# A change to a kernel

A Trainium2 kernel in raw Bass. Each change is traced through the code before it is run; then its result is given, and at the end why.

## The inputs

From the reference program:

~~~python
D_MODEL = 1024
BATCH = 1
SEQ = 256
DEPTH = 2
DEC_BATCH = 8
DEC_SEQ = 1
PAST_LEN = 1024
PAGE_SIZE = 128
N_MIXERS = 4
GROUP_WIDTH = D_MODEL // N_MIXERS
HEAD_DIM = 64
N_GROUP_HEADS = GROUP_WIDTH // HEAD_DIM
MIX_WIDTH = N_MIXERS * GROUP_WIDTH
D_FF = ((8 * D_MODEL // 3 + 127) // 128) * 128
ROPE_THETA = 500000.0
ROPE_DIM = HEAD_DIM // 4
DILATED_PATTERNS = ((128, 1), (512, 4), (2048, 16))
WINDOW_MAX = 2048
FOX_BLOCK = 128
FORGET_BIAS_MEAN = 3.0
GDN_CHUNK = 64
CONV_W = 4
GMLP_CHUNK = 128
NORM_EPS = 1e-6
PROJ_SIZES = (GROUP_WIDTH,) * 3 + (GROUP_WIDTH,) * 3 + (N_GROUP_HEADS,) + (GROUP_WIDTH,) * 4 + (N_GROUP_HEADS,) * 2 + (GROUP_WIDTH,) * 2
PROJ_WIDTH = sum(PROJ_SIZES)
kernel_name = 'hybrid_dilated_fox_gdn_gmlp_decoder_step'
~~~

The reference program's inputs, by name, type and shape:

~~~text
x_prompt: float32 [1, 256, 1024]
x_sample: float32 [8, 1, 1024]
cache_fox_k: float32 [80, 2, 128, 4, 64]
cache_fox_v: float32 [80, 2, 128, 4, 64]
cache_fox_logf: float32 [80, 2, 128, 4]
page_table: int32 [8, 8]
state_swa_k: float32 [8, 2, 1024, 4, 64]
state_swa_v: float32 [8, 2, 1024, 4, 64]
state_gdn_s: float32 [8, 2, 4, 64, 64]
state_gdn_conv: float32 [8, 2, 3, 768]
norm_g: float32 [2, 6, 1024]
w_in: float32 [2, 1024, 3084]
w_out: float32 [2, 1024, 1024]
out_norm_g: float32 [2, 4, 4, 64]
fox_bias: float32 [2, 4]
gdn_conv_w: float32 [2, 4, 768]
gdn_a_log: float32 [2, 4]
gdn_dt_bias: float32 [2, 4]
gmlp_ws: float32 [2, 4, 128, 128]
gmlp_bs: float32 [2, 4, 128]
gmlp_norm_g: float32 [2, 256]
ffn1_gate: float32 [2, 1024, 2816]
ffn1_up: float32 [2, 1024, 2816]
ffn1_down: float32 [2, 2816, 1024]
ffn2_gate: float32 [2, 1024, 2816]
ffn2_up: float32 [2, 1024, 2816]
ffn2_down: float32 [2, 2816, 1024]
~~~

## The kernel

This version passes the check below. Parts that the changes do not touch are left out, as marked.

~~~python
from contextlib import ExitStack
import numpy as np
import concourse.bass as bass
from concourse import mybir
F32 = mybir.dt.float32
F32R = mybir.dt.float32r
I32 = mybir.dt.int32
ALU = mybir.AluOpType
ACT = mybir.ActivationFunctionType
AX = mybir.AxisListType
RMAX = bass.bass_isa.ReduceOp.max
P = 128
D = 1024
KT = D // P
# ... lines 15 to 17 left out
N = L + B
DEPTH = 2
# ... lines 20 to 41 left out
def constants():
# ... lines 43 to 92 left out
    scale = np.ones((P, 1))
    scale[0:32] = HD ** -0.5
    put("q_scale", scale)
# ... lines 96 to 99 left out
PER = {
# ... lines 101 to 105 left out
    "mm_done1": 77, "n_hi": 24, "n_ready": 24, "o_att": 2, "o_hi": 8, "o_mm": 2, "o_turned": 8, "oc_in": 16,
    "oc_mm": 2, "oms": 4, "p_exp": 16, "p_state": 4, "p_turned": 6, "pa_taken": 13, "par_in": 48, "par_taken": 3, "par_turned": 2,
    "pd_taken": 12, "prod": 16, "ptr_act": 4, "ptr_dve": 2, "pv_mm": 4, "q_in0": 64, "q_in1": 64, "q_pre": 32, "qk_act": 1,
    "qk_dve": 1, "qk_n": 2, "qk_turned": 1, "qkt": 2, "regroup": 80, "rhs1": 1, "rms": 6, "rope": 2, "row_in": 112, "row_max": 2,
    "rows": 1, "s13": 4, "s_conv": 1, "s_conv_raw": 1, "s_exp": 4, "s_max": 4, "s_max_all": 4, "s_out": 1, "s_red": 16,
    "s_silu": 1, "s_state": 1, "s_state_out": 128, "scores": 2, "sg": 1, "sk_prod": 3, "silu": 44, "silu_z": 2, "sk": 2, "sk_mm": 2,
# ... lines 112 to 118 stand in the diff
    PH = ["gu1", "dn1", "wi", "wo", "gu2", "dn2"]
    PAIRS = dict(zip(PH, [GU_P, DN_P, WI_P, WO_P, GU_P, DN_P]))
    P0 = {n: sum(PAIRS[m] for m in PH[:k]) for k, n in enumerate(PH)}
    INC = {"gu1": 2, "dn1": 1, "wi": 2, "wo": 2, "gu2": 2, "dn2": 1}
    TOTAL = {n: PAIRS[n] * INC[n] - (1 if n == "wi" else 0) for n in PH}
    M0 = {n: sum(TOTAL[m] for m in PH[:k]) for k, n in enumerate(PH)}
    FULL = ((0, 1024), (1024, 2048))
    HALVES = {"gu1": FULL, "dn1": ((0, 768), (768, 1408)), "wi": FULL, "wi_last": ((0, 256), (256, 512)),
              "wo": FULL, "gu2": FULL, "dn2": ((0, 768), (768, 1408))}
    ctx = ExitStack()
    with ctx:
# ... lines 130 to 136 left out
        x = place("x", [P, KT, N])
# ... lines 138 to 140 left out
        gains = place("gains", [P, 2, 48])
# ... lines 142 to 161 left out
        whi = [place(f"whi{s}", [P, 2048], F32R) for s in range(2)]
# ... lines 163 to 185 left out
        yt = place("yt", [P, KT, N], at=k_at)
        sq8 = place("sq8", [P, KT, N], at=k_at + 4 * KT * N)
        v_at = here[0]
        vslot = place("vslot", [P, 2, NKT, GW + 1])
        nhi = place("nhi", [P, KT, N], F32R, at=v_at)
        nlo = place("nlo", [P, KT, N], F32R, at=v_at + 4 * KT * N)
# ... lines 192 to 214 left out
        r_pre = ptr[:, 2, 0:N]
# ... lines 216 to 229 left out
        ps = ctx.enter_context(nc.psum_tensor("ps", [P, 8, 512], F32))
# ... lines 231 to 245 left out
        def S(name):
            if name not in sems:
                sems[name] = ctx.enter_context(nc.semaphore(name))
            return sems[name]
        lay = [0]
        def V(name, n, ahead=0):
            return n + PER[name] * (lay[0] + ahead)
        def gain(of, e, t):
            return gains[:, of % 2, 8 * e + t:8 * e + t + 1]
        class Chain:
            def __init__(self, eng, name):
                self.eng, self.name, self.n = eng, name, 0
            def __call__(self, ins):
                ins.then_inc(S(self.name), 1)
                self.n += 1
# ... lines 261 to 266 stand in the diff
            @blk.sync
            def _(sp):
                sp.dma_start(const[:, 0:P], io["const"][:, 0:P]).then_inc(S("id_in"), 16)
                for a in range(NT):
                    sp.dma_start(xin[:, a, :], io["x_prompt"][0, a * P:(a + 1) * P, :]).then_inc(S("x_in"), 16)
                sp.dma_start(xin[0:B, 2, :], io["x_sample"].rearrange("b t d -> (b t) d")).then_inc(S("x_in"), 16)
# ... lines 273 to 275 left out
                for l in range(DEPTH):
                    lay[0] = l
                    def load(name, s, pair, dst, src):
                        if not (isinstance(pair, int) and pair == 0 and l == 0):
                            sp.wait_ge(S(f"w_lo{s}"), V(f"w_lo{s}", 2 * pair))
                        sp.dma_start(dst, src).then_inc(S(f"w_raw{s}"), 16)
                    def wide(s, pair, w, j):
                        load("", s, pair, kt_view(raw[s][:, :], 8),
                             w.rearrange("(k p) m -> p k m", p=P)[:, :, bass.ds(j * 256, 256)])
# ... lines 285 to 288 left out
                    def dn(k, j):
                        base = P0[f"dn{k}"]
                        v = io[f"ffn{k}_down"][l].rearrange("(k p) m -> p k m", p=P)
                        for s in range(2):
                            load("", s, base + j, kt_view(raw[s][:, 0:1408], 11), v[:, 11 * s:11 * s + 11, bass.ds(j * P, P)])
# ... lines 294 to 308 left out
                    for dst, src, n in ((param12[:, 0:4], io["fox_bias"], 4), (param12[:, 4:8], io["gdn_dt_bias"], 4),
                                        (a_log[:, :], io["gdn_a_log"], 4), (gv[:, :], io["gmlp_norm_g"], GW)):
                        sp.dma_start(dst, bc(src[l], n)).then_inc(S("row_in"), 16)
# ... lines 312 to 322 left out
                    def pages(first, n):
                        for k in range(n):
                            page = sp.value_load(ptab[0:1, bass.ds(first + k, 1)], min_val=0, max_val=io["n_pool"] - 1)
                            sp.dma_start(d_logf[bass.ds(first + k, 1)], io["cache_fox_logf"][bass.ds(page, 1), l].rearrange("o p h -> o (p h)")).then_inc(S("logf_pre"), 16)
# ... lines 327 to 331 left out
                    with sp.Fori(0, DN_P) as j:
                        dn(1, j)
                        pages(j * 3 + 4 * (GU_P - 1), 3)
                    with sp.Fori(0, WI_P - 1) as j:
                        for s in range(2):
                            load("", s, P0["wi"] + j, kt_view(raw[s][:, :], 8),
                                 io["w_in"][l].rearrange("(k p) m -> p k m", p=P)[:, :, bass.ds(j * 512 + s * 256, 256)])
# ... lines 339 to 342 left out
                    sp.wait_ge(S("n_ready"), V("n_ready", 16))
                    sp.dma_start(otok[0:B * NPG, 0, 0:512], d_logf).then_inc(S("logf_in"), 16)
                    page_of = {}
                    def read_pages(b):
                        for g in range(NPG):
                            page_of[b, g] = sp.value_load(ptab[0:1, bass.ds(b * NPG + g, 1)], min_val=0, max_val=io["n_pool"] - 1)
                    def window(dst, i, b, src, sem):
                        a = io[src][b, l].rearrange("r h d -> r (h d)")
# ... lines 351 to 353 left out
                    def keys(b):
# ... lines 355 to 358 left out
                        for g in range(NPG):
                            sp.dma_start(kslot[:, i, g, :], io["cache_fox_k"][bass.ds(page_of[b, g], 1), l].rearrange("o p h d -> p (o h d)")).then_inc(S(f"k_in{i}"), 16)
                        window(kslot, i, b, "state_swa_k", S(f"k_in{i}"))
                    def vals(b):
# ... lines 363 to 365 left out
                        for g in range(NPG):
                            sp.dma_start(vslot[:, i, g, 0:GW], io["cache_fox_v"][bass.ds(page_of[b, g], 1), l].rearrange("o p h d -> p (o h d)")).then_inc(S(f"v_in{i}"), 16)
# ... lines 368 to 467 left out
                    if l + 1 < DEPTH:
# ... lines 469 to 471 left out
                    with sp.Fori(0, DN_P) as j:
                        dn(2, j)
# ... lines 474 to 479 left out
                sp.wait_ge(S("stored"), 288 * DEPTH)
            @blk.scalar
            def _(act):
                ch = Chain(act, "act_ch")
                for l in range(DEPTH):
                    lay[0] = l
                    last = lambda n: {"wi": "wi_last"}.get(n, n)
                    def hi(n, j, s, special=None, ahead=0):
                        pair = P0[n] + j
                        act.wait_ge(S(f"w_raw{s}"), V(f"w_raw{s}", 16 * (pair + 1), ahead))
                        done = M0[n] + INC[n] * j
                        if not (isinstance(done, int) and done == 0 and l + ahead == 0):
                            act.wait_ge(S(f"mm_done{s}"), V(f"mm_done{s}", done, ahead))
                        for a, b in HALVES[special or n]:
                            act.activation(whi[s][:, a:b], raw[s][:, a:b], ACT.Copy).then_inc(S(f"w_hi{s}"), 1)
                    def hi_first(n, i, ahead=0):
                        act.wait_ge(S("w_raw1"), V("w_raw1", 16 * (P0[n] + 1), ahead))
                        if M0[n] or l + ahead:
                            act.wait_ge(S("mm_done1"), V("mm_done1", M0[n], ahead))
                        act.activation(columns(whi[1], i), columns(raw[1], i), ACT.Copy).then_inc(S("w_hi1"), 1)
                    def gu_step(k, j, nxt, first=False):
                        n = f"gu{k}"
                        if first:
                            hi(*nxt, 0)
                        for f in range(2):
                            act.wait_ge(S("gate_taken"), V("gate_taken", 22 * (k - 1) + 2 * j + f + 3))
                            act.activation(s_t[:, f, :], s_t[:, f, :], ACT.Silu).then_inc(S("silu"), 1)
                        if not first:
                            hi(*nxt, 0)
                        for f in range(2):
                            act.wait_ge(S("h_full"), V("h_full", 22 * (k - 1) + 2 * j + f + 1))
# ... lines 511 to 522 stand in the diff
                            if nxt[m]:
                                hi(*nxt[m], 0, ahead=ahead * m)
# ... lines 525 to 533 stand in the diff
                    def branch_end(e, bank, nxt, ahead=0):
# ... lines 535 to 546 stand in the diff
                        act.preload_act_table_set("natural_log_exp_and_others")
# ... lines 548 to 555 stand in the diff
                        pre(0)
                        hi("gu1", 0, 0)
                        for i in range(2):
                            hi_first("gu1", i)
                        act.wait_ge(S("const_in"), 48)
                    rms_of(0)
# ... lines 562 to 573 left out
                    def wi_step(j, nxt):
                        hi("wi", j + 1, 0, special=nxt)
                        hi("wi", j + 1, 1, special=nxt)
# ... lines 577 to 579 left out
                    for g in range(7):
# ... lines 581 to 584 left out
                        act.activation(tok[:, 0, 512 * g:512 * g + w], ps[:, bk, c0:c0 + w], ACT.Copy).then_inc(S("tok_act"), 1)
                        act.wait_ge(S("turned"), V("turned", 3 * g + 3))
                        act.activation(smp[:, 512 * g:512 * g + w], ps[0:B, bk + 2, c0:c0 + w], ACT.Copy).then_inc(S("tok_act"), 1)
# ... lines 588 to 590 left out
                    ch(act.activation(gate_t[:, :, :], gate_t[:, :, :], ACT.Exp, scale=-1.0))
# ... lines 592 to 597 left out
                    def softmax(m):
                        act.wait_ge(S("row_max"), V("row_max", m + 1))
                        for h in range(H):
                            for t in range(NT):
                                sl = slice(0, P) if t == 0 else slice(P, 3 * P)
                                act.activation(smx[:, h, sl], (smx if m else ps)[:, h, sl], ACT.Exp, scale=1.0 if m else HD ** -0.5, bias=small[:, 32 + 4 * t + h:33 + 4 * t + h],
                                               accum_out=small[:, 40 + 4 * t + h:41 + 4 * t + h]).then_inc(S("p_exp"), 1)
                    def probs_out(m):
                        for i, k in enumerate((0, 2)):
                            act.wait_ge(S("p_turned"), V("p_turned", 3 * m + k + 1))
                            act.activation(ptr[:, k, :], ps[:, k, :], ACT.Copy).then_inc(S("ptr_act"), 1)
# ... lines 609 to 622 left out
                    act.activation(ck[:, 0, 0:512], ps[:, 4, :], ACT.Copy).then_inc(S("ck_act"), 1)
                    act.activation(ck[:, 0, 512:896], ps[:, 5, 0:384], ACT.Copy).then_inc(S("ck_act"), 1)
# ... lines 625 to 632 left out
                    act.activation(small[0:64, 0:1], small[0:64, 0:1], ACT.Exp, scale=-0.5).then_inc(S("mix_r"), 1)
                    act.wait_ge(S("qk_turned"), V("qk_turned", 1))
                    act.activation(qkT[:, :, 0:P], ps[:, 4, :].rearrange("p (t n) -> p t n", t=4), ACT.Copy).then_inc(S("qk_act"), 1)
# ... lines 636 to 640 left out
                    act.activation(small[:, 8:24], small[:, 8:24], ACT.Exp, scale=-0.5).then_inc(S("mix_r"), 1)
                    act.wait_ge(S("mix_ss"), V("mix_ss", 3))
                    ch(act.activation(small[:, 24:27], small[:, 24:27], ACT.Ln, bias=C("eps"), scale=1.0 / GW))
                    act.activation(small[:, 24:27], small[:, 24:27], ACT.Exp, scale=-0.5).then_inc(S("mix_r"), 1)
                    act.wait_ge(S("kq_turned"), V("kq_turned", 1))
                    act.activation(kqT[:, 0:2, :, 0:P], ps[:, 4, :].rearrange("p (k a n) -> p k a n", k=2, a=2), ACT.Copy).then_inc(S("kq_act"), 1)
                    act.activation(kqT[:, 2, :, 0:P], ps[:, 5, 0:256].rearrange("p (a n) -> p a n", a=2), ACT.Copy).then_inc(S("kq_act"), 1)
                    sample_exp(1)
                    act.wait_ge(S("tt_turned"), V("tt_turned", 2))
                    for t in range(NT):
                        act.activation(tm[:, t, :], ps[:, 4 + t, :], ACT.Copy).then_inc(S("tm_act"), 1)
# ... lines 652 to 656 left out
                    for t in range(NT):
                        for k, h in enumerate((0, 1, 2, 3, 4, 5, 6, 7, 12, 13, 14, 15)):
                            ins = act.activation(sqt[:, 512 * t + 64 * (k % 8):512 * t + 64 * (k % 8) + 64] if k < 8 else ptr[:, 2, 256 * t + 64 * (k - 8):256 * t + 64 * (k - 8) + 64],
                                                 otok[:, t, h * HD:(h + 1) * HD], ACT.Square, accum_out=small[:, 64 + 16 * t + h:65 + 16 * t + h])
                    ch(ins)
                    for h in range(H):
                        ins = act.activation(sqt[0:B, h * HD:(h + 1) * HD], smp_o[:, 768 + h * HD:768 + (h + 1) * HD], ACT.Square, accum_out=small[0:B, 108 + h:109 + h])
# ... lines 664 to 666 left out
                    for k, r in enumerate(parts):
                        ins = act.activation(r, r, ACT.Ln, bias=C("eps", B if k == 2 else P), scale=1.0 / HD)
                    ch(ins)
                    for r in parts:
                        ins = act.activation(r, r, ACT.Exp, scale=-0.5)
# ... lines 672 to 675 left out
                    ch(act.activation(o_ss[:, :, 8:12], o_ss[:, :, 8:12], ACT.Ln, bias=C("eps"), scale=1.0 / HD))
                    act.activation(o_ss[:, :, 8:12], o_ss[:, :, 8:12], ACT.Exp, scale=-0.5).then_inc(S("mix_r"), 1)
# ... lines 678 to 680 left out
                    ch(act.activation(small[0:B, 104:108], small[0:B, 104:108], ACT.Ln, bias=C("eps", B), scale=1.0 / HD))
                    act.activation(small[0:B, 104:108], small[0:B, 104:108], ACT.Exp, scale=-0.5).then_inc(S("mix_r"), 1)
                    act.wait_ge(S("mix_ss"), V("mix_ss", 6))
                    ch(act.activation(small[0:B, 96:104], small[0:B, 96:104], ACT.Ln, bias=C("eps", B), scale=1.0 / HD))
                    act.activation(small[0:B, 96:104], small[0:B, 96:104], ACT.Exp, scale=-0.5).then_inc(S("mix_r"), 1)
                    hi("wo", 0, 1)
                    for t in range(KT):
                        act.wait_ge(S("o_turned"), V("o_turned", t + 1))
                        act.activation(nhi[:, t, :], ps[:, t, 0:N], ACT.Copy).then_inc(S("o_hi"), 1)
                    for j in range(WO_P):
                        nxt = ("wo", 1) if j == 0 else ("gu2", 0)
                        for s in range(2):
# ... lines 693 to 699 stand in the diff
                    branch_end(3, 3, ("gu2", 0))
                    pre(4)
                    rms_of(4)
                    gu_step(2, 0, ("gu2", 1), first=True)
                    with act.Fori(1, GU_P - 1) as j:
                        gu_step(2, j, ("gu2", j + 1))
# ... lines 706 to 709 left out
                    more = l + 1 < DEPTH
                    dn_pair(2, DN_P // 2 - 1, [("dn2", DN_P - 1), ("gu1", 0) if more else None], ahead=1)
                    if more:
                        act.wait_ge(S("gain_taken"), l + 2)
                        pre(0, ahead=1)
                for t in range(KT):
                    act.wait_ge(S("y_turned"), t + 1)
                    act.activation(xin[:, 0:2, t * P:(t + 1) * P], ps[:, t % 4, 0:L].rearrange("p (a n) -> p a n", a=2), ACT.Copy).then_inc(S("y_taken"), 1)
                    act.activation(xin[0:B, 2, t * P:(t + 1) * P], ps[0:B, t % 4, L:L + P], ACT.Copy).then_inc(S("y_taken"), 1)
            @blk.gpsimd
            def _(pool):
# ... lines 721 to 725 left out
                for l in range(DEPTH):
                    lay[0] = l
                    tt_ = pool.tensor_tensor
                    def sumsq(e):
                        pool.wait_ge(S("sq"), V("sq", 8 * e + 2))
                        ch(tt_(ss_acc[:, :], sq8[:, 0, :], sq8[:, 1, :], ALU.add))
                        tiles = KT - e % 2
                        for t in range(2, tiles):
                            pool.wait_ge(S("sq"), V("sq", 8 * e + t + 1))
                            ins = tt_(ss_acc[:, :], ss_acc[:, :], sq8[:, t, :], ALU.add)
# ... lines 736 to 746 left out
                    pool.wait_ge(S("x_new"), V("x_new", 16))
                    pool.wait_ge(S("sq"), V("sq", 24))
# ... lines 749 to 764 left out
                    ch(tt_(cv[:, 4, :], cv[:, 4, :], cv[:, 5, :], ALU.add))
                    ch(tt_(cv[:, 4, :], cv[:, 4, :], cv[:, 6, :], ALU.add))
                    tt_(acc, acc, cv[:, 4, :], ALU.add).then_inc(S("s_conv_raw"), 1)
# ... lines 768 to 808 left out
            def _(dve):
                ch = Chain(dve, "dve_ch")
                for l in range(DEPTH):
                    lay[0] = l
                    tt2, ts, stt, red = dve.tensor_tensor, dve.tensor_scalar, dve.scalar_tensor_tensor, dve.tensor_reduce
                    def lo(n, j, s, special=None, ahead=0):
                        for i, (a, b) in enumerate(HALVES[special or n]):
                            dve.wait_ge(S(f"w_hi{s}"), V(f"w_hi{s}", 2 * (P0[n] + j) + i + 1, ahead))
                            tt2(wlo[s][:, a:b], raw[s][:, a:b], whi[s][:, a:b].bitcast(F32), ALU.subtract).then_inc(S(f"w_lo{s}"), 1)
                    def lo_first(n, i, ahead=0):
                        dve.wait_ge(S("w_hi1"), V("w_hi1", 2 * P0[n] + i + 1, ahead))
                        tt2(columns(wlo[1], i), columns(raw[1], i), columns(whi[1], i).bitcast(F32), ALU.subtract).then_inc(S("w_lo1"), 1)
                    def gu_step(k, j, nxt):
                        n = f"gu{k}"
                        for f in range(2):
                            dve.wait_ge(S("mm_done0"), V("mm_done0", M0[n] + 2 * j + f + 1))
                            tt2(s_t[:, f, :], ps[:, f, 0:N], r_pre, ALU.mult).then_inc(S("gate_taken"), 1)
                        lo(*nxt, 0)
                        for f in range(2):
                            dve.wait_ge(S("mm_done1"), V("mm_done1", M0[n] + 2 * j + f + 1))
                            tt2(h_t[:, f, :], ps[:, 2 + f, 0:N], r_pre, ALU.mult).then_inc(S("up_taken"), 1)
# ... lines 830 to 832 left out
                            dve.wait_ge(S("h_hi"), V("h_hi", 22 * (k - 1) + 2 * j + f + 1))
                            at = bass.ds(2 * j + f, 1)
                            tt2(hlo[:, at, :].rearrange("p o n -> p (o n)"), h_t[:, f, :],
                                hhi[:, at, :].rearrange("p o n -> p (o n)").bitcast(F32), ALU.subtract).then_inc(S("h_ready"), 1)
                        lo(*nxt, 1)
                    def rsqrt_of(e):
# ... lines 839 to 850 stand in the diff
                    def next_lo(e, t):
                        if e < 5:
                            lo_n(e + 1, t)
                        elif l + 1 < DEPTH:
                            lo_n(0, t, ahead=1)
# ... lines 856 to 862 stand in the diff
                        got = ps[:, 6, L + B:L + B + 48].rearrange("p (e t) -> p e t", e=6)
                        dve.tensor_copy(g[:, 0:5:2, :], got[:, 0:5:2, :])
                        dve.tensor_copy(g[:, 3, :], got[:, 3, :])
                        ts(g[:, 1:6:4, :], got[:, 1:6:4, :], 0.5, None, ALU.mult).then_inc(S("gain_taken"), 1)
                        dve.wait_ge(S("gain_taken"), of + 1)
                    if l == 0:
# ... lines 869 to 872 left out
                        for t in range(KT):
                            dve.wait_ge(S("x_turned"), t + 1)
                            dve.tensor_copy(x[:, t, :], ps[:, t, 0:N]).then_inc(S("x_new"), 1)
                            if t:
                                lo_n(0, t - 1)
                        lo_n(0, KT - 1)
# ... lines 879 to 903 left out
                    def wi_step(j, nxt):
                        for i in range(2):
                            dve.wait_ge(S("mm_done0"), V("mm_done0", M0["wi"] + 2 * j + i + 1))
                            tt2(proj[:, bass.ds(4 * j + i, 1), :].rearrange("p o n -> p (o n)"), ps[:, i, 0:N], r_pre, ALU.mult).then_inc(S("pa_taken"), 1)
                        lo("wi", j + 1, 0, special=nxt)
                        for i in range(2):
                            dve.wait_ge(S("mm_done1"), V("mm_done1", M0["wi"] + 2 * j + i + 1))
                            tt2(proj[:, bass.ds(4 * j + 2 + i, 1), :].rearrange("p o n -> p (o n)"), ps[:, 2 + i, 0:N], r_pre, ALU.mult).then_inc(S("pd_taken"), 1)
                        lo("wi", j + 1, 1, special=nxt)
# ... lines 913 to 916 left out
                    tt2(proj[:, NPT - 1, :], ps[:, 0, 0:N], r_pre, ALU.mult).then_inc(S("pa_taken"), 1)
# ... lines 918 to 931 left out
                    ch(tt2(gate_in[:, :, :], gate_in[:, :, :], param12[:, :].unsqueeze(1).broadcast_to([P, 3, 12]), ALU.add))
                    tt2(gate_in[:, :, :], gate_in[:, :, :], C("sign").unsqueeze(1).broadcast_to([P, 3, 12]), ALU.mult).then_inc(S("gate_dve"), 1)
                    def rope(src, parts, t, cos, sin, w):
                        a, b = src[..., 0:8], src[..., 8:16]
# ... lines 936 to 938 left out
                        if t:
                            for u in range(t):
# ... lines 941 to 946 left out
                                tt2(aa, tmp[0][:, u], tmp[1][:, u], ALU.subtract)
                                ins = tt2(bb, tmp[2][:, u], tmp[3][:, u], ALU.add)
                                if u < t - 1:
                                    ch(ins)
                        else:
# ... lines 952 to 955 left out
                            tt2(a, tmp[0], tmp[1], ALU.subtract)
                            ins = tt2(b, tmp[2], tmp[3], ALU.add)
# ... lines 958 to 962 left out
                    ch(stt(gate[:, :, :], gate_in[:, :, :], 0.0, gate_t[:, :, :], ALU.max, ALU.add))
# ... lines 964 to 969 left out
                    def conv(t):
                        src = proj[:, CT0 + t, :]
                        ch(ts(conv_t[:, t, :], src[:, 0:L], cwt[:, t, 3:4], None, ALU.mult))
                        for k in (1, 2, 3):
                            ins = stt(conv_t[:, t, k:L], src[:, 0:L - k], cwt[:, t, 3 - k:4 - k], conv_t[:, t, k:L], ALU.mult, ALU.add)
# ... lines 975 to 987 left out
                    tt2(eg[:, 2, :].rearrange("p (t k) -> p t k", t=2), tot, cg, ALU.subtract).then_inc(S("cum_sb"), 1)
# ... lines 989 to 1029 left out
                    def sample_add(b):
                        i, u = b % 2, 2 * (b // 2 % 2) + b % 2
                        dve.wait_ge(S("prod"), V("prod", 2 * b + 1))
                        red(s13[:, u, 0:NPG, :], four_(kslot[:, i, 0:NPG, :]), AX.X, ALU.add).then_inc(S("s_red"), 1)
                        dve.wait_ge(S("prod"), V("prod", 2 * b + 2))
                        red(s13[:, u, FOX_PG:FOX_PG + CACHE_T, :], four_(kslot[:, i, NPG:NKT, :]), AX.X, ALU.add).then_inc(S("s_red"), 1)
# ... lines 1036 to 1053 left out
                    def sample_shift(j):
# ... lines 1055 to 1059 left out
                        tt2(two[:, :, FOX_PG:NPAGE, :], two[:, :, FOX_PG:NPAGE, :],
                            pmax_all[:, :, 1, :].unsqueeze(2).broadcast_to([P, 2, SWA_PG, H]), ALU.subtract).then_inc(S("s13"), 1)
                    def sample_out(j):
# ... lines 1063 to 1066 left out
                        stt(oms[:, j, :], ps[0:OROWS, 7, 0:GW], den, C("head_block", OROWS), ALU.mult, ALU.mult).then_inc(S("oms"), 1)
# ... lines 1068 to 1089 left out
                    red(small[0:64, 0:1], cv[0:64, 7, :], AX.X, ALU.add).then_inc(S("mix_ss"), 1)
# ... lines 1091 to 1114 left out
                    red(small[0:B, 26:27], kb2[0:B, 0:GW], AX.X, ALU.add).then_inc(S("mix_ss"), 1)
# ... lines 1116 to 1146 left out
                    stt(smp[:, VD:VD + GW], smp[:, VD:VD + GW], small[0:B, 26:27], gv[0:B, :], ALU.mult, ALU.mult).then_inc(S("gmlp_v"), 1)
# ... lines 1148 to 1170 left out
                    tt2(h8(tt[:, :, :]), wide("ident"), h8(tt[:, :, :]), ALU.subtract).then_inc(S("tt0"), 1)
                    sample_add(4)
                    eb = small[:, 120:121]
                    def state_sum(k):
                        dve.wait_ge(S("sk_prod"), V("sk_prod", 2 * k + 1))
                        red(sk_r[:, :], skp[:, :, :].rearrange("p k v -> p v k"), AX.X, ALU.add).then_inc(S("sk"), 1)
# ... lines 1177 to 1181 left out
                    def state_new():
                        dve.wait_ge(S("sk_prod"), V("sk_prod", 2))
                        stt(state[:, :, :], state[:, :, :], eb, skp[:, :, :], ALU.mult, ALU.subtract).then_inc(S("s_state"), 1)
# ... lines 1185 to 1190 left out
                    for k, b in enumerate(LEVELS):
# ... lines 1192 to 1197 left out
                        for t in range(NT):
# ... lines 1199 to 1203 left out
                            tt2(part(tt[:, t, :], 1), part(tt[:, t, :], 1), part(ps[:, 3 * t + 2, :], 1), ALU.subtract).then_inc(S(f"lev{t}"), 1)
# ... lines 1205 to 1217 left out
                    tt2(kb_n[:, 0, :], ck[:, 1, COFF + 2 * GW:COFF + 3 * GW], kb_n[:, 0, :], ALU.subtract).then_inc(S("rhs1"), 1)
# ... lines 1219 to 1226 left out
                    def square_c(t):
                        ch(tt2(kb_n[:, 0, :], cs[:, t], cs[:, t], ALU.mult))
                        return red(ss_c[:, t], kb_n[:, 0, :].rearrange("p (h d) -> p h d", h=H), AX.X, ALU.add)
                    ch(square_c(0))
                    dve.wait_ge(S("oc_mm"), V("oc_mm", 2))
                    ch(tt2(otok[:, 1, 512:768], kb_n[:, 1, :], ps[:, 1, 0:GW], ALU.add))
                    square_c(1).then_inc(S("mix_ss"), 1)
                    for h in range(H):
                        p0 = 64 * (h % 2)
                        sl = st_s[p0:p0 + 64, h // 2, :]
                        stt(sl, sl, eg[p0:p0 + 64, 1, 4 + h:5 + h], ps[p0:p0 + 64, 2, 64 * (h // 2):64 * (h // 2) + 64], ALU.mult, ALU.add).then_inc(S("p_state"), 1)
# ... lines 1238 to 1241 left out
                    def smp_square(a, b):
                        ch(tt2(sqt[0:B, a:b], smp_o[:, a:b], smp_o[:, a:b], ALU.mult))
                        red(small[0:B, 96 + a // HD:96 + b // HD], sqt[0:B, a:b].rearrange("p (h d) -> p h d", d=HD), AX.X, ALU.add).then_inc(S("mix_ss"), 1)
# ... lines 1245 to 1254 left out
                    ch(tt2(smp_o[:, 0:512], smp_o[:, 0:512], ps[0:B, 5, :], ALU.add))
# ... lines 1256 to 1260 left out
                    for t in range(KT):
                        dve.wait_ge(S("o_hi"), V("o_hi", t + 1))
                        tt2(nlo[:, t, :], ps[:, t, 0:N], nhi[:, t, :].bitcast(F32), ALU.subtract).then_inc(S("mix_ready"), 1)
# ... lines 1264 to 1266 left out
                    lo("gu2", 0, 0)
                    lo_first("gu2", 0)
                    post(3)
                    lo_first("gu2", 1)
                    rsqrt_of(4)
                    with dve.Fori(0, GU_P - 1) as j:
                        gu_step(2, j, ("gu2", j + 1))
                    gu_step(2, GU_P - 1, ("dn2", 0))
                    if l + 1 < DEPTH:
# ... lines 1276 to 1279 left out
                    if l + 1 < DEPTH:
                        lo("gu1", 0, 0, ahead=1)
                        lo_first("gu1", 0, ahead=1)
                    post(5)
                    if l + 1 < DEPTH:
                        lo_first("gu1", 1, ahead=1)
            @blk.tensor
            def _(pe):
                for l in range(DEPTH):
                    lay[0] = l
                    mm, tr = pe.matmul, pe.transpose
                    def three(out, s, woff, hi_, lo_, first, last):
                        wh, wl = whi[s][:, woff:woff + P], wlo[s][:, woff:woff + P]
                        mm(out, wh, hi_, start=first, stop=False)
                        mm(out, wh, lo_, start=False, stop=False)
                        return mm(out, wl, hi_, start=False, stop=last)
                    def split_ready(n, j, s, part):
                        pe.wait_ge(S(f"w_lo{s}"), V(f"w_lo{s}", 2 * (P0[n] + j) + part + 1))
                    def wide_chunk(n, j, s, banks, free):
                        for i in range(2):
                            free(i)
                            for k in range(KT):
                                if i == 0 and k in (0, 4):
                                    split_ready(n, j, s, k // 4)
                                ins = three(ps[:, banks[i], 0:N], s, k * 256 + i * P, nhi[:, k, :], nlo[:, k, :], k == 0, k == KT - 1)
                            ins.then_inc(S(f"mm_done{s}"), 1)
                    def by_tile(n, sem, base):
                        for k in range(KT):
# ... lines 1308 to 1310 left out
                            for i in range(2):
                                ins = three(ps[:, i, 0:N], 0, k * 256 + i * P, nhi[:, k, :], nlo[:, k, :], k == 0, k == KT - 1)
                                if k == KT - 1:
                                    ins.then_inc(S("mm_done0"), 1)
                    def keep_busy(n):
# ... lines 1316 to 1322 stand in the diff
                            for s, i in ((0, 0), (0, 1), (1, 0)):
                                if (s, i) == (0, 0) and k in (0, 4):
                                    split_ready(n, 0, 0, k // 4)
                                if s == 1 and k == 0:
                                    split_ready(n, 0, 1, 0)
                                ins = three(ps[:, 2 * s + i, 0:N], s, k * 256 + i * P, nhi[:, k, :], nlo[:, k, :], k == 0, k == KT - 1)
                                if k == KT - 1:
# ... lines 1330 to 1332 left out
                        for k in range(KT):
                            ins = three(ps[:, 3, 0:N], 1, k * 256 + P, nhi[:, k, :], nlo[:, k, :], k == 0, k == KT - 1)
# ... lines 1335 to 1339 left out
                    def dn_pair(k, q):
                        n, e = f"dn{k}", {1: 1, 2: 5}[k]
                        for m in range(2):
                            j = 2 * q + m
                            pe.wait_ge(S("sq"), V("sq", 8 * e + j - 1))
# ... lines 1345 to 1351 left out
                    def ss(e):
                        pe.wait_ge(S("ss_acc"), V("ss_acc", e + 1))
                        ins = mm(ps[:, 7, 0:N], C("mean"), ss_acc[:, :], start=True, stop=e % 2 == 0)
                        if e % 2:
                            pe.wait_ge(S("sq"), V("sq", 8 * (e + 1)))
                            ins = mm(ps[:, 7, 0:N], C("mean"), sq8[:, KT - 1, :], start=False, stop=True)
# ... lines 1358 to 1361 left out
                    if l == 0:
# ... lines 1363 to 1365 left out
                        for t in range(KT):
# ... lines 1367 to 1398 left out
                    for s in range(2):
                        for k in range(4):
# ... lines 1401 to 1403 left out
                            ins = three(ps[:, 0, 0:N], s, k * P, nhi[:, t, :], nlo[:, t, :], t == 0, t == KT - 1)
# ... lines 1405 to 1424 left out
                    mm(dec, C("after"), lfs, start=True, stop=False)
                    v3 = lambda ap: ap.rearrange("p (q g) -> p q g", g=NPG)
                    for s in range(1, NPG):
                        mm(v3(dec)[:, :, 0:NPG - s], ones, v3(lfs)[:, :, s:NPG], start=False, stop=False, skip_group_check=True)
# ... lines 1429 to 1446 left out
                    mm(ps[:, 5, 20:24], ones, gate[:, 1, 4:8], start=True, stop=True).then_inc(S("gate_mm"), 1)
                    pe.wait_ge(S("lf_sb"), V("lf_sb", 2))
                    mm(dec, C("ones", B), own_lf, start=False, stop=True).then_inc(S("dec_mm"), 1)
# ... lines 1450 to 1493 left out
                    def spread_max(j):
                        pe.wait_ge(S("max_diag"), V("max_diag", j + 1))
                        mm(ps[:, 7, 384:400], C("ones", 16), top[:, 0:16], start=True, stop=True).then_inc(S("s_max_all"), 1)
# ... lines 1497 to 1573 left out
                    def state_mm(k):
                        pe.wait_ge(S("sk"), V("sk", k + 1))
                        mm(ps[:, 6, 0:HD], C("same_state"), sk_r[:, :], start=True, stop=True).then_inc(S("sk_mm"), 1)
# ... lines 1577 to 1655 left out
                    def free_y(j, s):
                        return lambda i: pe.wait_ge(S("sq"), V("sq", 24 + 4 * j + 2 * s + i - 3)) if j else None
# ... lines 1658 to 1672 left out
                for t in range(KT):
                    pe.wait_ge(S("x_new"), 8 + PER["x_new"] * DEPTH - KT + t + 1)
# ... lines 1675 to 1709 left out
~~~

## The check

Each version is built for the chip and then run in the instruction-level simulator with its race detector on. The run must end, and the outputs must be finite and agree with the reference within bounds. A version can fail by a data race, a semaphore race, a deadlock, NaN or inf, wrong values, a read of memory that it has not written, or a refusal by the build. The simulator fills memory that was never written with NaN and refuses most reads of bytes that still belong to an earlier tile.

## Change 1, to the kernel above

~~~diff
--- before.py
+++ after.py
@@ -112,7 +112,7 @@
     "slot_ones": 2, "slot_zero": 4, "so": 1, "so_mm": 2, "sq": 48, "ss": 6, "ss_acc": 6, "st": 1, "state_in": 288, "stored": 288,
     "tm_act": 2, "tok_act": 14, "tok_dve": 7, "tt0": 1, "tt_turned": 2, "turned": 21, "up_taken": 44, "v_in0": 704, "v_in1": 704,
     "v_n": 1, "v_new": 1, "v_own": 1, "vn": 2, "vn_mm": 2, "w_hi0": 94, "w_hi1": 94, "w_lo0": 94, "w_lo1": 94, "w_raw0": 752, "w_raw1": 752,
-    "x_new": 24, "y_copied": 24, "y_mm0": 6, "y_mm1": 6, "ys0": 6, "ys1": 6, "z_mm0": 6, "z_mm1": 6,
+    "scaled": 24, "x_kept": 24, "x_new": 24, "y_copied": 24, "y_mm0": 6, "y_mm1": 6, "ys0": 6, "ys1": 6, "z_mm0": 6, "z_mm1": 6,
 }
 def build(nc, io):
     GU_P, DN_P, WI_P, WO_P = FT // 2, KT, 7, 2
@@ -261,6 +261,8 @@
                 self.eng.wait_ge(S(self.name), self.n)
         def kt_view(ap, k):
             return ap.rearrange("p (k m) -> p k m", k=k)
+        def x_bank(t):
+            return ps[:, (4, 6, 5)[t % 3], 0:N]
         def columns(w, i):
             return kt_view(w[:, :], KT)[:, :, i * P:(i + 1) * P]
         with nc.Block() as blk:
@@ -511,12 +513,13 @@
                             act.activation(hhi[:, bass.ds(2 * j + f, 1), :].rearrange("p o n -> p (o n)"),
                                            h_t[:, f, :], ACT.Copy).then_inc(S("h_hi"), 1)
                         hi(*nxt, 1)
-                    def copy_y(t, bank):
-                        act.activation(yt[:, bass.ds(t, 1), :].rearrange("p o n -> p (o n)"), ps[:, bank, 0:N], ACT.Copy).then_inc(S("y_copied"), 1)
+                    def copy_y(e, t, bank):
+                        g = gains[:, l % 2, bass.ds(8 * e + t, 1)]
+                        act.activation(yt[:, bass.ds(t, 1), :].rearrange("p o n -> p (o n)"), ps[:, bank, 0:N], ACT.Copy, scale=g).then_inc(S("y_copied"), 1)
                     def square_y(t, bank):
                         act.activation(sq8[:, bass.ds(t, 1), :].rearrange("p o n -> p (o n)"), ps[:, bank, 0:N], ACT.Square).then_inc(S("sq"), 1)
                     def dn_pair(k, q, nxt, ahead=0):
-                        n = f"dn{k}"
+                        n, e = f"dn{k}", {1: 1, 2: 5}[k]
                         for m in range(2):
                             j = 2 * q + m
                             at_end = m == 1 and isinstance(q, int)
@@ -525,9 +528,9 @@
                             act.wait_ge(S("mm_done1"), V("mm_done1", M0[n] + j + 1))
                             if at_end:
                                 square_y(j, 4 + m)
-                                branch_end({1: 1, 2: 5}[k], 4 + m, nxt[m], ahead)
+                                branch_end(e, 4 + m, nxt[m], ahead)
                             else:
-                                copy_y(j, 4 + m)
+                                copy_y(e, j, 4 + m)
                                 square_y(j, 4 + m)
                                 if nxt[m]:
                                     hi(*nxt[m], 1, ahead=ahead * m)
@@ -535,12 +538,12 @@
                         if nxt:
                             hi_first(nxt[0], 0, ahead)
                         rms_of(e)
-                        copy_y(KT - 1, bank)
+                        copy_y(e, KT - 1, bank)
                         if nxt:
                             hi_first(nxt[0], 1, ahead)
                     def rms_of(e):
                         act.wait_ge(S("ss"), V("ss", e + 1))
-                        r = ps[:, 6, 0:N] if e % 2 else r_pre
+                        r = ps[:, 7, 0:N] if e % 2 else r_pre
                         ch(act.activation(r, ps[:, 7, 0:N], ACT.Ln, bias=C("eps")))
                         act.activation(r, r, ACT.Exp, scale=-0.5).then_inc(S("rms"), 1)
                     def load_table():
@@ -548,8 +551,12 @@
                     def pre(e, ahead=0):
                         for t in range(KT):
                             act.wait_ge(S("x_new"), V("x_new", 8 * (e // 2) + t + 1, ahead))
-                            act.activation(nhi[:, t, :], x[:, t, :], ACT.Copy, scale=gain(l + ahead, e, t)).then_inc(S("n_hi"), 1)
-                            act.activation(sq8[:, t, :], x[:, t, :], ACT.Square).then_inc(S("sq"), 1)
+                            at_start = e == 0 and l + ahead == 0
+                            src = x[:, t, :] if at_start else x_bank(t)
+                            act.activation(nhi[:, t, :], src, ACT.Copy, scale=gain(l + ahead, e, t)).then_inc(S("n_hi"), 1)
+                            act.activation(sq8[:, t, :], src, ACT.Square).then_inc(S("sq"), 1)
+                            if not at_start:
+                                act.activation(x[:, t, :], src, ACT.Copy).then_inc(S("x_kept"), 1)
                     if l == 0:
                         act.sem_inc(S("gate_taken"), 2)
                         act.wait_ge(S("gain_taken"), 1)
@@ -693,7 +700,7 @@
                             for i in range(2):
                                 act.wait_ge(S(f"mm_done{s}"), V(f"mm_done{s}", M0["wo"] + 2 * j + i + 1))
                                 if (j, s, i) != (WO_P - 1, 1, 1):
-                                    copy_y(4 * j + 2 * s + i, 2 * s + i)
+                                    copy_y(3, 4 * j + 2 * s + i, 2 * s + i)
                                 square_y(4 * j + 2 * s + i, 2 * s + i)
                             if (j, s) != (WO_P - 1, 1):
                                 hi(*nxt, s)
@@ -839,12 +846,22 @@
                         dve.wait_ge(S("rms"), V("rms", e + 1))
                     def post(e):
                         rsqrt_of(e)
+                        b = 8 * (e // 2)
+                        to_x = e == 5 and l + 1 == DEPTH
+                        def scaled(t):
+                            if t in (0, 2):
+                                dve.wait_ge(S("y_copied"), V("y_copied", b + (KT if t else KT - 1)))
+                            if t >= 3 and not to_x:
+                                dve.wait_ge(S("x_kept"), V("x_kept", b + t - 2))
+                            tt2(x_bank(t), yt[:, t, :], ps[:, 7, 0:N], ALU.mult).then_inc(S("scaled"), 1)
+                        if l or e > 1:
+                            dve.wait_ge(S("x_kept"), V("x_kept", b))
+                        scaled(0)
                         for t in range(KT):
-                            if t in (0, KT - 1):
-                                dve.wait_ge(S("y_copied"), V("y_copied", 8 * (e // 2) + (KT if t else KT - 1)))
-                            u = ps[:, (4, 7)[t % 2], 0:N]
-                            ch(stt(u, yt[:, t, :], gain(l, e, t), ps[:, 6, 0:N], ALU.mult, ALU.mult))
-                            tt2(x[:, t, :], x[:, t, :], u, ALU.add).then_inc(S("x_new"), 1)
+                            if t + 1 < KT:
+                                scaled(t + 1)
+                            dve.wait_ge(S("scaled"), V("scaled", b + t + 1))
+                            tt2(x[:, t, :] if to_x else x_bank(t), x[:, t, :], x_bank(t), ALU.add).then_inc(S("x_new"), 1)
                             if t:
                                 next_lo(e, t - 1)
                         next_lo(e, KT - 1)
@@ -856,7 +873,8 @@
                     def lo_n(e, t, ahead=0):
                         dve.wait_ge(S("n_hi"), V("n_hi", 8 * (e // 2) + t + 1, ahead))
                         dve.wait_ge(S("x_new"), V("x_new", 8 * (e // 2) + t + 1, ahead))
-                        stt(nlo[:, t, :], x[:, t, :], gain(l + ahead, e, t), nhi[:, t, :].bitcast(F32), ALU.mult, ALU.subtract).then_inc(S("n_ready"), 1)
+                        src = x[:, t, :] if e == 0 and l + ahead == 0 else x_bank(t)
+                        stt(nlo[:, t, :], src, gain(l + ahead, e, t), nhi[:, t, :].bitcast(F32), ALU.mult, ALU.subtract).then_inc(S("n_ready"), 1)
                     def take_gains(of):
                         dve.wait_ge(S("gain_turned"), of + 1)
                         g = gains[:, of % 2, :].rearrange("p (e t) -> p e t", e=6)
@@ -1316,7 +1334,7 @@
                         for part in range(2):
                             split_ready(n, 0, 0, part)
                         for _ in range(24):
-                            mm(ps[:, 5 if n == "gu2" else 3, 0:N], whi[0][:, 0:P], whi[0][:, P:P + N], start=True, stop=True)
+                            mm(ps[:, 0, 0:N], whi[0][:, 0:P], whi[0][:, P:P + N], start=True, stop=True)
                     def first_pair(n, e):
                         for k in range(KT):
                             pe.wait_ge(S("n_ready"), V("n_ready", 8 * (e // 2) + max(k + 1, 3 if e == 0 and l == 0 else 1)))
~~~

### Trace

1. The hunks in order.
- `PER` gains `"scaled": 24` and `"x_kept": 24`.
- `x_bank(t)` names PSUM bank 4, 6 or 5 for t%3 = 0, 1, 2.
- `copy_y(e, t, bank)` scales by a [P,1] slice of `gains`, at a register offset inside loops. `dn_pair` and the wo loop pass `e`.
- `rms_of` keeps the odd r in bank 7 instead of bank 6.
- `pre` reads `x_bank(t)`, except in layer 0 at e=0, and adds a copy back to `x` with `x_kept`.
- `post` is rebuilt around `scaled(t)`, banks 4/6/5 and bank 7.
- `lo_n` reads `x_bank(t)`.
- `keep_busy` writes bank 0 instead of banks 5 or 3.

2. Do the semaphore bases match? In layer 0, `pre(0)` has `at_start` true and adds nothing to `x_kept`. `pre(2)` brings it to 8, `pre(4)` to 16 and `pre(0, ahead=1)` to 24, which equals `PER`. Layer 0 `post(1)` has b=0 and skips the opening wait. `post(3)` waits for 8 and `post(5)` for 16. Layer 1 `post(1)` waits V=24, `post(3)` 32, `post(5)` 40 = 24+8+8. Every value is reached before it is needed. `scaled` rises by 8 per `post`, three times a layer, so b+t+1 is exact. Each name has one incrementing engine.

3. The rotation by hand, from `post(1)`.
- Before the loop, `scaled(0)` fills bank 4.
- t=0: `scaled(1)` fills bank 6, the add lands in bank 4, and x_new rises.
- t=1: `scaled(2)` fills bank 5, the add goes to bank 6, then `next_lo(0)` reads bank 4.
- t=2: `scaled(3)` writes bank 4 after `x_kept` ≥ b+1, so ScalarE has finished nhi, Square and Copy of tile 0. VectorE's own `next_lo(0)` precedes it on the FIFO queue.
- t=4: `scaled(5)` writes bank 5 after `x_kept` ≥ b+3, so tile 2 is kept, and `next_lo(2)` was issued at t=3.
- t=6: `scaled(7)` writes bank 6 after b+5, which covers tile 4.
- t=7: no further `scaled`; add 7, `next_lo(6)`, `next_lo(7)`.

No bank is overwritten early. The read-after-write from `scaled` to the add is covered by the wait on `scaled` b+t+1.

4. Can this deadlock? `x_kept` for tile t-3 needs only `x_new` of that tile, issued three iterations earlier. In the printed e=3 case `branch_end(3, 3, ...)` is followed at once by `pre(4)`. For `post(5)` in layer 0, ScalarE waits `gain_taken` ≥ l+2 before `pre`. VectorE's lines 1276 to 1279 are left out, but `next_lo(5, t)` uses gain l+1, so those gains must already be taken. The ScalarE lines around the end of branch 1 and `pre(2)` are left out too. No cycle shows in the printed lines.

5. Last layer: `to_x` is true, so the add writes `x`, no `x_kept` wait beyond the first is asked, and no `pre` reads the banks. `scaled(t+1)` reuses the bank of tile t-2, whose add stands earlier on the same queue. The final TensorE wait on `x_new`, 8+72-8+t+1, is met by this `post`, and `x` is what it reads.

6. Who reads `x` in SBUF? The add at e=3 reads values that ScalarE copied; the opening wait for b covers all eight tiles. ScalarE's Copy into x[:, t] follows VectorE's read of it through `x_new`. In layer 0 `post(1)` reads VectorE's own initial copies.

7. Is the y data free to be overwritten? At e=1, tiles 6 and 7 lie in banks 4 and 5. `rms` implies `ss`, which needs all eight `sq`, so every Square is over. `scaled(0)` waits for `y_copied` b+7, covering tile 6 in bank 4. `scaled(2)`, the first write to bank 5, waits for b+8, covering the late `copy_y(e, KT - 1, bank)`. `yt[:, 7]` is covered by the same wait. At e=3 the y banks are 0 to 3.

8. Does r in bank 7 survive? `rms_of` runs Ln in place, chains, then Exp. VectorE reads r in bank 7 only in `scaled`. The next TensorE write is `ss(e+1)`, after `ss_acc`, which needs `sq` of tile 7, which needs `x_new` of tile 7, after `scaled(7)`. Bank 7 is no longer a scratch bank. Closed.

9. When is each x bank used again? The gate, up and proj results taken by VectorE depend on `r_pre`, whose Exp follows `pre` on ScalarE, so they imply all `x_kept`. The down products in banks 4 and 5 come after those. Bank 6 also holds transposed gains at columns N to N+48. The TensorE lines that write them are left out; VectorE used bank 6 as r before, so that phase was already separated from `post`, and the window now extends only through `pre`.

10. `keep_busy` in bank 0 for gu2: it waits for `w_lo0` of gu2 pair 0, which waits for `w_hi0`, which ScalarE raises after `copy_y` and `square_y` of wo j=1, s=0, banks 0 and 1. For layer 1 gu1 and for wi, bank 0 last held a gate product, read by VectorE long before. In layer 0 gu1, the initial turned x lies in banks 0 to 7; the call site is left out, and bank 3 would have had the same exposure.

11. Operands. `scaled` reads `yt` in SBUF and bank 7: one PSUM tensor. The add reads `x` and one bank. `lo_n` reads one bank, an SBUF scalar and `nhi`. All PSUM writes are fp32. The Trainium skill's PSUM page allows one PSUM tensor input on VectorE, so these are legal. The scale of `copy_y` is [P,1] with offset 8e+t, at most 47, inside 48. In the loops t is a register expression; the Trainium skill does not say whether a pointer scalar may take one, so a build risk stays. The value y·g·r is unchanged in order of multiplication, and slot l%2 still holds this layer's gains.

12. Can two engines touch one bank at once? `lo_n(t)` waits for `n_hi` t+1, and right after that nhi write ScalarE runs Square and Copy on the same bank. VectorE's read of bank 4 can therefore overlap ScalarE's read of bank 4. The PSUM page of the Trainium skill counts a ScalarE read against a VectorE read in one bank and quadrant as a collision on silicon. No semaphore orders them: `lo_n` waits for neither `sq` nor `x_kept`. For the order of the data, two reads leave no hazard. Whether the check's detector flags two reads is not shown by any printed line. The exposure is real on the chip and is the strongest reason for a failure here.

13. Writes against reads in one bank: VectorE's add into bank t comes before ScalarE's reads by `x_new`, and `scaled(t+3)` comes after them by `x_kept`. Every conflicting pair with a write is ordered.

14. Weighing: counts, rotation, reuse and values close. The riskiest new access is `scaled(t)` overwriting a bank that ScalarE read, closed by `dve.wait_ge(S("x_kept"), V("x_kept", b + t - 2))`. Left open are the overlap of two reads in step 12, first in rank, then the register offset of the scale in step 11. Neither is a hazard of data order, so the forecast is a pass in the simulator, with a bank conflict as the main alternative.

Verdict before the run: it passes the check (chance of passing: 66 in 100).

### Result

The version failed with a data race.

~~~text
PsumBankConflict: PSUM bank conflict (core 0): DVE READ(ps) and the earlier Activation READ(ps) both use PSUM bank 4, partitions 0-31, and nothing orders them: the earlier instruction is Activation instruction #164 and engine DVE is only synchronized with Activation instructions through #162.
Prior Instruction I-3383 : ACT Activation out=[dt.float32@x_49_set:[[2112, 128], [1, 264]]] in=[dt.float32@ps_set+2048:[[4096, 128], [1, 264]], 0, 1, 0] func=ActivationFunctionType.Copy  update:S[x_kept]++1
Current Instruction I-5413 : DVE TensorScalarPtr wait:S[x_new]>=9 out=[dt.float32r@nlo_97_set:[[2112, 128], [1, 264]]] in=[dt.float32@ps_set+2048:[[4096, 128], [1, 264]], dt.float32@gains_53_set+16:[[96, 128], [1, 1]], dt.float32@nhi_96_set:[[2112, 128], [1, 264]]] op0=AluOpType.mult reverse0=False op1=AluOpType.subtract reverse1=False apply_transpose=False is_tensor_scalar_addr=False is_scalar_tensor_tensor=True is_tensor_tensor_scan=False negate_second_output=False  update:S[n_ready]++1
~~~

## Trying a fix

Step 12 found this fault: DVE I-5413 is `lo_n(2, 0)`, waiting `x_new` >= 9; Activation #164, I-3383, is the bank 4 Copy raising `x_kept`, beyond #162. `lo_n` must wait for its tile's `x_kept`, which covers Square and Copy together.

~~~diff
--- before.py
+++ after.py
@@ -874,4 +874,6 @@
                         dve.wait_ge(S("n_hi"), V("n_hi", 8 * (e // 2) + t + 1, ahead))
                         dve.wait_ge(S("x_new"), V("x_new", 8 * (e // 2) + t + 1, ahead))
+                        if e or l + ahead:
+                            dve.wait_ge(S("x_kept"), V("x_kept", 8 * (e // 2) + t - 7, ahead))
                         src = x[:, t, :] if e == 0 and l + ahead == 0 else x_bank(t)
                         stt(nlo[:, t, :], src, gain(l + ahead, e, t), nhi[:, t, :].bitcast(F32), ALU.mult, ALU.subtract).then_inc(S("n_ready"), 1)
~~~

The counts are t+1 at e=2, t+9 at e=4 and t+17 before layer 1, each plus 24 per layer, matching `pre`. ScalarE needs only `x_new` of that tile to reach them, so no cycle arises. `n_ready` now also implies that the bank was kept, which protects later TensorE writes. The main risk is a second conflict hidden so far, such as the gain transposes in bank 6, whose lines are left out. Chance of passing: 82 in 100.

The patched version failed with a data race.

~~~text
RaceCondition: Single-core race (core 0)
WRITE(ps) without proper synchronization with prior op READ(ps) which is DVE instruction #198, but this WRITE is only synchronized with DVE instructions through #195.
Prior Instruction I-5414 : DVE TensorScalarPtr wait:S[x_kept]>=1 out=[dt.float32r@nlo_97_set:[[2112, 128], [1, 264]]] in=[dt.float32@ps_set+2048:[[4096, 128], [1, 264]], dt.float32@gains_53_set+16:[[96, 128], [1, 1]], dt.float32@nhi_96_set:[[2112, 128], [1, 264]]] op0=AluOpType.mult reverse0=False op1=AluOpType.subtract reverse1=False apply_transpose=False is_tensor_scalar_addr=False is_scalar_tensor_tensor=True is_tensor_tensor_scan=False negate_second_output=False  update:S[n_ready]++1
[cut]
~~~

### A second try, on top of the first

The two-read conflict is gone: I-5414 now waits `x_kept` >= 1, so the patch cured it and a same-queue hazard shows behind it. The message is cut, so the writer is not named. It is very likely `scaled(3)` in `post(1)`: if `lo_n(2, 0)` is DVE #198, then `scaled(2)`, add 1 precede it as #196, #197, and add 0 is #195. `scaled(3)` overwrites bank 4 after `x_kept` >= 1, which reaches back only through `x_new` to add 0, #195. Queue order does not stand for completion, so step 3's FIFO argument fails. A repair needs `n_ready` of tile t-3: V count b+8+(t-3)+1 = b+t+6, which implies `x_kept` too. With `to_x` the last reader is the add, so `x_new` with the same count is needed there.

~~~diff
--- before.py
+++ after.py
@@ -852,6 +852,7 @@
                             if t in (0, 2):
                                 dve.wait_ge(S("y_copied"), V("y_copied", b + (KT if t else KT - 1)))
-                            if t >= 3 and not to_x:
-                                dve.wait_ge(S("x_kept"), V("x_kept", b + t - 2))
+                            if t >= 3:
+                                last_use = "x_new" if to_x else "n_ready"
+                                dve.wait_ge(S(last_use), V(last_use, b + t + 6))
                             tt2(x_bank(t), yt[:, t, :], ps[:, 7, 0:N], ALU.mult).then_inc(S("scaled"), 1)
                         if l or e > 1:
~~~

At `scaled(t)` the last `lo_n` issued is that of tile t-3, and in the last branch add t-3 is already issued, so neither wait can deadlock. Both semaphores rise by 24 a layer after an initial 8 before `post(1)`, so b+t+6 is exact at e=1, 3 and 5. ScalarE's reads stay covered through `x_kept` inside `lo_n`. Still open are the left-out gain transposes in bank 6 and `keep_busy` in bank 0. Chance of passing: 80 in 100.

The patched version passed the check.

The run confirms `x_kept` in `lo_n`, then completion waits before a bank is rewritten; the patched version was not run on a chip. The patch cures the fault. It gives up the overlap of `lo_n` with ScalarE's Square and Copy, and the issue of `scaled` behind an uncompleted last use. The second forecast's count of 24 a layer holds for `x_new`; `n_ready` rises by only 16 in the last layer, whose last branch issues no `lo_n` and waits on `x_new` instead. The `x_new` wait under `to_x` was not run alone. The left-out lines that the forecasts leave open passed unchanged, and the printed lines show no other place to mend.

## Why change 1 failed

The message gives the rule: two engines' accesses to one PSUM bank and partition group must be ordered, reads included. An increment on the first of three ScalarE reads orders only that first. The PSUM page of the Trainium skill says the same for the chip.

The second run adds another rule. Its message is cut before the writer, so `scaled(3)` is read from the instruction numbers, and the run that passed agrees with that reading. Here the detector wants VectorE's last read of the bytes completed, and known to be completed through a wait or an explicit drain, before VectorE's next write to them. Two instructions standing in order on one queue do not supply that. Tile t-3's last use is `lo_n`, or the add when `to_x` holds, so the count to wait for is that of `n_ready` or `x_new`.

A chip would be exposed to the first fault. The page measured ScalarE-read with VectorE-read in one bank × quadrant: error 1004, and readers that mostly return wrong data. This kernel was not run there, and the runs do not show what a chip does with the second.

Before the change, `lo_n` and both `pre` instructions read `x` in SBUF, so no bank was shared there.

The trace in hindsight. Step 12 found the pair and the missing wait, then set it aside: "Whether the check's detector flags two reads is not shown by any printed line." The check as printed does not name bank conflicts, but it runs a race detector, and the page cited counts reads against reads, so this deserved the verdict. Step 14 ranked it first yet forecast a pass because it was no "hazard of data order"; step 13 had tested only pairs with a write.

Step 3 closed VectorE's reuse of a bank with "`next_lo(0)` precedes it on the FIFO queue", and step 5 leaned on the same queue for the last layer. The second run refused such a write. For the same reason step 13's "Every conflicting pair with a write is ordered" is false, since it leaves out `lo_n`'s read against `scaled`'s write, and step 14's claim that reuse closes falls with it. The patched version waits for completion in both cases and passed; whether the last layer alone would have been refused was not tested.

Step 4 miscounts: `scaled(t + 1)` needs the tile added two iterations earlier, not three. Step 5 miscounts the final TensorE wait: `PER["x_new"] * DEPTH` is 24 · 2 = 48, not 72, so the wait is for 8+48-8+t+1, at most 56, which the last `post` does reach. Step 11's doubt about the register-offset scale is answered for the build, since the kernel reached the race detector.

To carry over. When operands move from SBUF to PSUM, list every access of each bank and 32-partition quadrant by TensorE, ScalarE and VectorE, reads included, and between two engines require a semaphore that covers the last one, since an increment on the first of three reads orders only that first. Ask the same before an engine overwrites bytes that it last read itself: place on the queue is not completion.
